# A change to a kernel

A Trainium2 kernel in raw Bass. Each change is traced through the code before it is run; then its result is given, and at the end why.

## The inputs

From the reference program:

~~~python
D_MODEL = 1024
BATCH = 1
SEQ = 512
DEPTH = 1
HEAD_DIM = 64
NSA_HEADS = 8
NSA_KV_GROUPS = 2
NSA_REP = NSA_HEADS // NSA_KV_GROUPS
SB_HEADS = 8
CMP_BLOCK = 32
CMP_STRIDE = 16
CMP_HIDDEN = 2 * HEAD_DIM
SEL_BLOCK = 64
SEL_TOPK = 8
WINDOW = 512
Q_BLOCK = 128
SEL_Q_CHUNK = 64
D_FF = -(-8 * D_MODEL // (3 * 256)) * 256
RMS_EPS = 1e-6
NEG_INF = -1e30
FORCE_PRIORITY = 1e4
ATTN_SCALE = 1.0 / math.sqrt(HEAD_DIM)
NSA_Q_DIM = NSA_HEADS * HEAD_DIM
NSA_KV_DIM = 6 * NSA_KV_GROUPS * HEAD_DIM
NSA_GATE_DIM = 3 * NSA_HEADS
SB_QKV_DIM = 3 * SB_HEADS * HEAD_DIM
MERGE_DIM = 2 * D_MODEL
D_IN = NSA_Q_DIM + NSA_KV_DIM + NSA_GATE_DIM + SB_QKV_DIM + MERGE_DIM
IN_SPLITS = (NSA_Q_DIM, NSA_Q_DIM + NSA_KV_DIM, NSA_Q_DIM + NSA_KV_DIM + NSA_GATE_DIM,
             NSA_Q_DIM + NSA_KV_DIM + NSA_GATE_DIM + SB_QKV_DIM)
PLE_DIM = 256
EPS = 1e-6
GM_WIDTH = 512
GM_GROUPS = 8
GM_CHUNK = 128
HG_HEADS = 4
HG_KEY = 128
HG_VAL = 128
HG_CHUNK = 64
HG_KW = HG_HEADS * HG_KEY
def setup_inputs(seed=0):
    out = dict(first_inputs(seed))
    for name, value in second_inputs(seed + 1).items():
        if name != "x":
            out[name + "_2"] = value
    return out
def setup_inputs(seed=0):
    import zlib
    import numpy as np
    out = dict(_drawn_inputs(seed))
    spreads = {}
    factors = {'cmp_pos_k': 53.061,
     'cmp_pos_v': 7.907,
     'gm_ln_g_2': 23.106,
     'gm_ln_b_2': 41.564,
     'hg_lb_param_2': 21.746,
     'g_ple_2': 6.163}
    for name, (base, spread) in spreads.items():
        noise = np.random.default_rng([zlib.crc32(name.encode()), seed]).standard_normal(out[name].shape)
        drawn = base * np.exp(spread * noise) if base else spread * noise
        out[name] = __import__('jax').numpy.asarray(drawn.astype(out[name].dtype))
    for name, factor in factors.items():
        out[name] = (out[name] * factor).astype(out[name].dtype)
    return out
~~~

## The kernel

This version passes the check below. Parts that the changes do not touch are left out, as marked.

~~~python
from contextlib import ExitStack, contextmanager
import numpy as np
import concourse.bass as bass
from concourse import mybir
ALU = mybir.AluOpType
ACT = mybir.ActivationFunctionType
AX = mybir.AxisListType
F32 = mybir.dt.float32
F32R = mybir.dt.float32r
I32 = mybir.dt.int32
U32 = mybir.dt.uint32
P = 128
# ... lines 13 to 15 left out
NT = T // P
CH = 512
HEADS = 8
# ... lines 19 to 24 left out
NC = 32
# ... lines 26 to 49 left out
        self.after = []
        self.arrived = [0] * (RING + 2)
        self.taken = [0] * (RING + 2)
# ... lines 53 to 67 left out
class Build:
# ... lines 69 to 87 left out
    def sb(self, name, shape, dt=F32):
        return self.ctx.enter_context(self.nc.sbuf_tensor(name, shape, dt))
    def open_work(self):
        self.work = ExitStack()
        self.ctx.callback(self.close_work)
        self.w1flat, self.u_big, self.scr = (
            self.work.enter_context(self.nc.sbuf_tensor(f"{n}_{self.reopened}", [P, k * U], F32, side="right"))
            for n, k in (("w1flat", 8), ("u_big", 13), ("scr", 4)))
        self.reopened += 1
    def open_tail(self):
# ... lines 98 to 100 left out
        def take(name, units, dt=F32):
            return self.work.enter_context(self.nc.sbuf_tensor(f"{name}_tail", [P, units * U], dt, side="right"))
        self.w1flat, self.u_big, self.scr = take("w1flat", 8), take("u_big", 9), take("scr", 3)
# ... lines 104 to 113 left out
    def parts(self, name, shape):
        return self.area.enter_context(self.nc.sbuf_tensor(name, shape, F32R, side="right"))
# ... lines 116 to 129 left out
        self.hTflat = reg
# ... lines 131 to 151 left out
    a, add = b.a, b.ch.add
# ... lines 153 to 174 left out
    b.ch.after[at] = [(LOW, KD), (HIGH, KD)]
# ... lines 176 to 185 left out
        b.c_merge2.append((gates, add(feature_tiles(a[up][0], 0, D), region=next(regions))))
# ... lines 187 to 206 left out
    b.ident = b.sb("ident", [P, P])
# ... lines 208 to 215 left out
def stage_modulation(b):
# ... lines 217 to 222 left out
    loads, x_in, pool_done, cols, cols_out, silu, added, squared, var, root, inv, y_done, turned, raw, summed, mod, mul, ev_a, ev_d = (
        b.sem(f"op_{n}") for n in ("loads", "x", "pool", "cols", "vcol", "silu", "added", "squared", "var", "root", "inv",
                                   "rows", "turn", "raw", "summed", "mod", "mul", "eva", "evd"))
    with ExitStack() as ps_ctx:
        psv, psc = (ps_ctx.enter_context(nc.psum_tensor(f"op_{n}", [P, CH], F32)) for n in ("v", "c"))
        ps = [ps_ctx.enter_context(nc.psum_tensor(f"op_ps{i}", [P, CH], F32)) for i in range(4)]
# ... lines 229 to 241 left out
        def _(pool):
            nc.gpsimd.memset(b.ident[:], 0.0).then_inc(pool_done, 1)
# ... lines 244 to 248 left out
        def _(pe):
            pe.wait_ge(pool_done, 3)
            pe.wait_ge(loads, 16 * (len(VROWS) + len(BY_ROWS)))
            nc.tensor.transpose(psv[:, 0:NV], vrow, b.ident[0:NV, 0:NV]).then_inc(cols, 1)
# ... lines 253 to 255 left out
            for j, c in enumerate(b.c_ada1):
                if j == 2:
                    for k in range(KD):
                        if k >= 4:
                            pe.wait_ge(raw, k - 3)
# ... lines 261 to 264 left out
                        mm.then_inc(turned, 1)
# ... lines 266 to 279 left out
        def _(dve):
# ... lines 281 to 304 left out
            for k in range(0, KD, 2):
                dve.wait_ge(raw, k + 1)
# ... lines 307 to 309 left out
        def _(act):
# ... lines 311 to 319 left out
            for t in range(NT):
                nc.scalar.activation(y[:, t, :], b.x[:, t, :], ACT.Copy, scale=ss[:, t:t + 1]).then_inc(y_done, 1)
            for k in range(KD):
                act.wait_ge(turned, k + 1)
                nc.scalar.copy(b.hT[:, k, :], ps[k % 4][:]).then_inc(raw, 1)
            act.wait_ge(mul, 1)
            for k in range(1, KD, 2):
                act.wait_ge(raw, k + 1)
                nc.scalar.activation(b.hT[:, k, :], b.hT[:, k, :], ACT.Identity, scale=b.mulcol[:, k:k + 1],
                                     bias=b.modcol[:, k:k + 1]).then_inc(ev_a, 1)
def stage_norm(b, name, mul, add, made=None, rows_out=None,
# ... lines 331 to 335 left out
    sq_a, sq_d, var, root, inv, y_a, y_d, turned, ev_a, ev_d, passd = (
# ... lines 337 to 347 left out
    with ExitStack() as ps_ctx:
        ps = [ps_ctx.enter_context(nc.psum_tensor(f"{name}_ps{i}", [P, CH], F32)) for i in range(KD)]
# ... lines 350 to 366 left out
        def _(act):
# ... lines 368 to 376 left out
            for t in range(0, NT, 2):
                nc.scalar.activation(y[:, t, :], b.x[:, t, :], ACT.Copy, scale=ss[:, 4 * passes - 4 + t:4 * passes - 3 + t]).then_inc(y_a, 1)
            for k in range(1, KD, 2):
                act.wait_ge(turned, k + 1)
                nc.scalar.activation(b.hT[:, k, :], ps[k][:], ACT.Identity, scale=mul[:, k:k + 1],
                                     bias=add[:, k:k + 1] if add is not None else 0.0).then_inc(ev_a, 1)
        @block.vector
        def _(dve):
# ... lines 385 to 407 left out
            for k in range(0, KD, 2):
                dve.wait_ge(turned, k + 1)
# ... lines 410 to 416 left out
        def _(pe):
            for t in range(NT):
                pe.wait_ge((y_a, y_d)[t % 2], t // 2 + 1)
                for k in range(KD):
                    mm = nc.tensor.transpose(ps[k][:, t * P:t * P + P], y[:, t, k * P:k * P + P], b.ident[:])
                    if t == NT - 1:
                        mm.then_inc(turned, 1)
def product_T(nc, ps, w, n0, hT, kt):
    for k in range(kt):
        mm = nc.tensor.matmul(ps, w[:, k, n0:n0 + P], hT[:, k, :], start=(k == 0), stop=(k == kt - 1))
# ... lines 427 to 429 left out
        mm = nc.tensor.matmul(ps, hT[:, k, t * P:t * P + P], w[:, k, :],
                              start=start and k == 0, stop=stop and k == kt - 1)
# ... lines 432 to 438 left out
class Parts:
    def __init__(self, b, name, units, release=True, wait=None):
        self.wait_in = wait or b.wait_chunk
        self.b, self.nc, self.units, self.release = b, b.nc, units, release
# ... lines 443 to 449 left out
    def act_h(self, act):
        for k in range(KD):
            self.nc.scalar.copy(self.h[0][:, k, :], self.b.hT[:, k, :]).then_inc(self.h_hi, 1)
# ... lines 453 to 456 left out
    def act_w(self, act, u):
# ... lines 458 to 463 left out
        self.nc.scalar.copy(self.unit(u, 0), v).then_inc(self.hi, 1)
# ... lines 465 to 469 left out
        c, v, last = self.units[u]
# ... lines 471 to 476 left out
    def pe_T(self, pe, u, bank, done=None):
# ... lines 478 to 506 left out
def stage_project1(b):
# ... lines 508 to 510 left out
    b.sqT = b.s_a[:, 4 * T:8 * T].rearrange("p (n t) -> p n t", n=4)
# ... lines 512 to 524 left out
    tiles += [(5, t, "wide", b.sv[:, t, :]) for t in range(4)]
# ... lines 526 to 530 left out
    units, unit_of = [], []
    for i, (c, n0, kind, _) in enumerate(tiles):
# ... lines 533 to 536 left out
        elif kind in ("q", "T", "dup"):
            units.append((b.c_in[c], b.chunk(b.c_in[c])[:, :, n0:n0 + P], False))
    with b.parts_area(), ExitStack() as ps_ctx:
        parts = Parts(b, "p1", units, release=False)
        ps = [ps_ctx.enter_context(nc.psum_tensor(f"p1_ps{i}", [P, CH], F32)) for i in range(NB)]
        block = ps_ctx.enter_context(nc.Block())
        @block.sync
        def _(sp):
            sp.dma_start(b.h_dram, b.hTflat[:]).then_inc(b.h_saved, 16)
# ... lines 546 to 552 left out
        def _(pe):
            for i, (c, n0, kind, _) in enumerate(tiles):
                if i >= NB and not (kind == "wide" and n0):
                    pe.wait_ge((ev_d, ev_a)[i % 2], (i - NB) // 2 + 1)
                bank = ps[i % NB]
                if kind in ("q", "T", "dup"):
                    parts.pe_T(pe, unit_of[i], bank[:])
                elif kind != "wide":
                    w = b.chunk(b.c_in[c])
                    b.wait_chunk(pe, b.c_in[c])
                    n = P if kind == "rows" else 24
                    for t in range(NT):
                        mm = product_rows(nc, bank[:, t * n:t * n + n], b.hT, t, w[:, :, n0:n0 + n], KD)
                elif n0 == 0:
                    for j in range(1, NT):
                        pe.wait_ge((ev_d, ev_a)[(i + j) % 2], (i + j - NB) // 2 + 1)
                    for j in range(4):
                        parts.pe_rows(pe, unit_of[i] + j, [ps[(i + t) % NB] for t in range(NT)], 2 * j)
                if kind in ("rows", "gate"):
# ... lines 572 to 577 left out
        def split_ahead(eng, split, i):
            first = 1 if i == 0 else until(i - 1)
            for u in range(first, until(i)):
                split(eng, u)
        def until(i):
            return len(units) if tiles[i][2] == "wide" else min(unit_of[i] + 2, len(units))
        def move(eng, copy, scaled, i, done):
            _, _, kind, dst = tiles[i]
            bank = ps[i % NB]
            if kind in ("rows", "gate"):
                eng.wait_ge(direct, directs(i))
            else:
                eng.wait_ge(parts.used, len(units) if kind == "wide" else unit_of[i] + 1)
            if kind == "q":
                last = scaled(dst, bank[:])
            elif kind in ("T", "wide"):
                last = copy(dst, bank[:])
            elif kind == "dup":
                for half in range(2):
                    for g in range(2):
                        last = copy(dst[64 * half:64 * half + 64, g, :], bank[64 * g:64 * g + 64, :])
            elif kind == "rows":
                last = copy(dst, bank[:].rearrange("p (t n) -> p t n", t=NT))
            else:
                last = copy(dst[:], bank[:, 0:NT * 24].rearrange("p (t n) -> p t n", t=NT))
# ... lines 603 to 630 left out
        def _(act):
            parts.act_w(act, 0)
            parts.act_h(act)
            for i in range(len(tiles)):
                split_ahead(act, parts.act_w, i)
                if i % 2:
                    move(act, nc.scalar.copy, lambda o, s: nc.scalar.mul(o, s, SCALE), i, ev_a)
def stage_compress(b):
# ... lines 639 to 646 left out
    kp = b.hTflat[:, 0:2 * 1024].rearrange("p (b g m n) -> p b g m n", b=2, g=GROUPS, m=CMP_BLOCK // 2)
    hid = b.hTflat[:, 2048:2048 + 4 * NC].rearrange("p (b g n) -> p b g n", b=2, g=2)
    kc = b.hTflat[:, 2304:2304 + 4 * NC].rearrange("p (o g n) -> p o g n", o=2, g=2)
    vbd = b.hTflat[:, 2560:2560 + 2 * REP * HD].rearrange("p (g n) -> p g n", g=2)
    cs = b.hTflat[:, 3072:4096].rearrange("p (t h n) -> p t h n", t=NT, h=HEADS)
    csum, cfac = (b.hTflat[:, i:i + NT * HEADS].rearrange("p (t h) -> p t h", t=NT) for i in (2432, 2464))
    pTc = b.hTflat[:, 0:2 * NT * P].rearrange("p (t g q) -> p t g q", t=NT, g=2)
    st = b.small
    pool, sel, win, hsum, hact, kcp, kco, dchain, sc, scm, expd, shared, pt, pte, o, gsig, vz = (
        b.sem(f"cmp_{n}") for n in ("pool", "sel", "win", "hsum", "hact", "kcp", "kco", "chain", "sc", "scm",
                                    "exp", "shared", "pt", "pte", "o", "gsig", "vz"))
    slopes = [2.0 ** -(h + 1) for h in range(HEADS)]
    with ExitStack() as ps_ctx:
        def bank(n):
            return ps_ctx.enter_context(nc.psum_tensor(f"cmp_{n}", [P, CH], F32))
        ps_k, ps_h, ps_t, ps_s = bank("k"), bank("h"), [bank("t0"), bank("t1")], [bank("s0"), bank("s1")]
        ps_pos, ps_o = ps_t[0], [bank("o0"), bank("o1"), ps_k, ps_h]
# ... lines 664 to 687 left out
        row_banks = [ps_o[0], ps_o[1], ps_t[1], ps_s[1]]
        @block.tensor
        def _(pe):
            for i in range(2 * KD):
                mm = nc.tensor.matmul(ps_s[0][:, i:i + 1], b.acc2[:, D + i * P:D + i * P + P], b.ones[:, 0:1], start=True, stop=True)
# ... lines 693 to 699 left out
            for i in range(2):
                mm = nc.tensor.transpose(ps_pos[:, 32 * i:32 * i + 32], posr[:, 2 * i * HD:2 * (i + 1) * HD], b.ident[0:32, 0:32])
# ... lines 702 to 718 left out
            for t in range(NT):
                for h in range(HEADS):
                    at = (t * HEADS + h) // 2 * NC
                    mm = nc.tensor.matmul(ps_s[h % 2][:, at:at + NC], b.qT[:, h // 2, t * P:t * P + P],
# ... lines 723 to 725 left out
            for t in range(NT):
                for g in range(2):
                    at = (t % 2 * 2 + g) * P
                    mm = nc.tensor.transpose(ps_t[t // 2][:, at:at + P], cs[:, t, g * REP:(g + 1) * REP, :].rearrange("p h n -> p (h n)"), b.ident[:])
# ... lines 730 to 732 left out
            for n in range(4):
                nc.tensor.matmul(ps_o[n][:], vbd[:, n // 2, n % 2 * P:n % 2 * P + P], pTc[:, :, n // 2, :],
                                 start=True, stop=True).then_inc(o, 1)
        @block.vector
        def _(dve):
            n = [0]
            def link(ins):
                n[0] += 1
                ins.then_inc(vz, 1)
                dve.wait_ge(vz, n[0])
            dve.wait_ge(mod_cols, 1)
            link(nc.vector.tensor_copy(b.modcol[:, 2 * KD:4 * KD], ps_s[0][:, 0:2 * KD]))
# ... lines 745 to 779 left out
            for odd in range(2):
                c = cs[:, :, odd::2, :]
                last = nc.vector.tensor_tensor(c, c, ps_s[odd][:].rearrange("p (t h n) -> p t h n", t=NT, h=HEADS // 2), ALU.add)
            link(last)
            wide = csum.unsqueeze(3).to_broadcast([P, NT, HEADS, NC])
            link(nc.vector.tensor_reduce(csum, cs, AX.X, ALU.max))
            link(nc.vector.tensor_tensor(cs, cs, wide, ALU.subtract))
            nc.vector.sem_inc(dchain, 1)
            dve.wait_ge(expd, 1)
            link(nc.vector.tensor_reduce(csum, cs, AX.X, ALU.add))
            link(nc.vector.reciprocal(cfac, csum))
            link(nc.vector.tensor_tensor(cfac, cfac, b.gate[:].rearrange("p t (h b) -> p t h b", b=3)[:, :, :, 0], ALU.mult))
            link(nc.vector.tensor_scalar(cfac[:, 0, :], cfac[:, 0, :], st[:, 40:41], None, ALU.mult))
            nc.vector.tensor_tensor(cs, cs, cfac.unsqueeze(3).to_broadcast([P, NT, HEADS, NC]), ALU.mult).then_inc(shared, 1)
            for i in range(2):
                dve.wait_ge(pt, i + 1)
                nc.vector.tensor_copy(pTc[:, 2 * i:2 * i + 2], ps_t[i][:].rearrange("p (t g q) -> p t g q", t=2, g=2)).then_inc(pte, 1)
            for n in range(0, 4, 2):
                dve.wait_ge(o, n + 1)
                nc.vector.tensor_copy(b.oa[:, n, :], ps_o[n][:])
        @block.scalar
        def _(act):
            nc.scalar.activation(b.gate[:], b.gate[:], ACT.Sigmoid).then_inc(gsig, 1)
            for i, bank_ in enumerate(row_banks):
                act.wait_ge(mod_rows, i + 1)
                nc.scalar.copy((b.g1row, b.g2row)[i // 2][:, i % 2 * CH:i % 2 * CH + CH], bank_[:]).then_inc(moved_rows, 1)
            act.wait_ge(hsum, 2)
            nc.scalar.activation(hid, ps_h[:, 0:4 * NC].rearrange("p (b g n) -> p b g n", b=2, g=2), ACT.Gelu_apprx_tanh).then_inc(hact, 1)
            act.wait_ge(dchain, 2)
            nc.scalar.activation(cs, cs, ACT.Exp).then_inc(expd, 1)
            for n in range(1, 4, 2):
                act.wait_ge(o, n + 1)
                nc.scalar.copy(b.oa[:, n, :], ps_o[n][:])
def stage_attention(b):
# ... lines 814 to 826 stand in the diff
    shares = pair(b.s_b, 4)
    negm = b.small[:, 0:4].rearrange("p (i e) -> p i e", i=2)
    fac = b.small[:, 24:40].rearrange("p (h b) -> p h b", b=2)
    zero = b.small[:, 41:42]
    (scored, taken, z_taken, p_soft, masked, chain, p_stick, pt_ready, copied, pv, o_moved, fac_made, widened,
     spread, shared, y_made) = (b.sem(f"at_{n}") for n in (
         "scored", "taken", "ztaken", "psoft", "masked", "chain", "pstick", "ptready", "copied", "pv", "omoved", "fac", "wide",
# ... lines 834 to 848 stand in the diff
        ps_s = [banks(f"s{i}", 2) for i in range(2)]
        ps_t = banks("t", 2)
        ps_o = [banks(f"o{i}", 1) for i in range(2)]
        block = ps_ctx.enter_context(nc.Block())
        @block.sync
        def _(sp):
            sp.dma_start(b.reg_a[:], b.h_dram).then_inc(b.h_back, 16)
        @block.tensor
# ... lines 857 to 877 stand in the diff
                        v = b.sv[:, c, h * HD:(h + 1) * HD] if kind == 2 else b.vv[kind][:, c, h // REP * HD:(h // REP + 1) * HD]
                        mm = nc.tensor.matmul(ps_o[n % 2][64 * e:64 * e + 64, 0, kind * P:kind * P + P], v,
                                              turned[i % 2][:, e, c * P:c * P + P], start=(c == 0), stop=(c == t))
                        if c == t:
                            mm.then_inc(pv, 1)
            for s in range(STEPS):
                i = at(s, 0)
# ... lines 885 to 894 stand in the diff
                        ks = b.skT[r, n, 0:k] if kind == 2 else b.kk[kind][r, n // 2, 0:k]
                        nc.tensor.matmul(ps_s[i % 2][:, e, 0:k], q, ks, start=True, stop=True).then_inc(scored, 1)
                t = block_end(s, 6)
                if t is not None:
                    pe.wait_ge(widened, 2 * t + 2)
                    pe.wait_ge(copied, min(s - 3, N))
                    for kind in range(2):
                        for n in range(4):
                            mm = nc.tensor.matmul(ps_t[:, kind, n * P:n * P + P], wide[kind][:, n * P:n * P + P], b.ident[:],
                                                  start=True, stop=True)
                    mm.then_inc(spread, 1)
                    if at(s, 4) is not None:
                        values(at(s, 4))
                    if at(s, 3) is not None:
                        pe.wait_ge(shared, t + 1)
                        turn(at(s, 3))
                else:
                    if at(s, 3) is not None:
                        turn(at(s, 3))
                    if at(s, 4) is not None:
                        values(at(s, 4))
        @block.vector
        def _(dve):
            n_ = [0]
            def link(ins):
                n_[0] += 1
                ins.then_inc(chain, 1)
                dve.wait_ge(chain, n_[0])
# ... lines 923 to 951 stand in the diff
                        last = nc.vector.tensor_tensor_scan(out=left[:, e, 0:k][:, ::-1], data0=w[:, e, 0:k][:, ::-1],
                                                            data1=zero.to_broadcast([P, k]), initial=1.0, op0=ALU.mult, op1=ALU.add)
                    link(last)
                    nc.vector.tensor_tensor(w[:, :, 0:k], left[:, :, 1:k + 1], left[:, :, 0:k], ALU.subtract).then_inc(p_stick, 1)
                t = block_end(s, 2)
                if t is not None:
                    dve.wait_ge(p_soft, 8 * (t + 1))
                    if t:
                        dve.wait_ge(widened, 2 * t)
                    gates = b.gate[:, t, :].rearrange("p (h b) -> p h b", b=3)
                    link(nc.vector.reciprocal(fac, b.rows2[:, t % 2]))
                    nc.vector.tensor_tensor(fac, fac, gates[:, :, 1:3], ALU.mult).then_inc(fac_made, 1)
                t = block_end(s, 7)
# ... lines 965 to 993 stand in the diff
                    if t:
                        act.wait_ge(y_made, t)
                    nc.scalar.copy(shares, ps_t[:]).then_inc(shared, 1)
                i = at(s, 3)
                if i is not None:
                    k = (units[i][0] + 1) * P
                    act.wait_ge(pt_ready, i + 1)
                    if i >= 2:
# ... lines 1002 to 1024 stand in the diff
                t = block_end(s, 3)
                if t is not None:
                    pool.wait_ge(fac_made, t + 1)
                    if t:
                        pool.wait_ge(spread, t)
                    for kind in range(2):
                        nc.gpsimd.tensor_copy(wide[kind].rearrange("p (h d) -> p h d", h=HEADS),
                                              fac[:, :, kind].unsqueeze(2).to_broadcast([P, HEADS, HD])).then_inc(widened, 1)
def stage_turn(b, name, jobs, move=None, reload=False):
    return
def stage_merge(b, name, chunks, yaT, ybT, mT, x_load=None, h_wait=None):
    if chunks is b.c_merge2:
        mixed_merge(b)
        return
    nc = b.nc
    ready, ev, gates, prod, add_ = (b.sem(f"{name}_{n}") for n in ("ready", "ev", "gates", "prod", "add"))
    sg = b.s_ab[:, 16 * U:20 * U].rearrange("p (i g n) -> p i g n", i=2, g=2)
    N = 2 * len(chunks)
    units = [(chunks[i // 2][0], b.chunk(chunks[i // 2][0], j)[:, :, i % 2 * P:i % 2 * P + P], False)
             for i in range(N) for j in range(2)]
    with b.parts_area(), ExitStack() as ps_ctx:
        parts = Parts(b, name, units)
        ps = [[ps_ctx.enter_context(nc.psum_tensor(f"{name}_ps{i}{j}", [P, CH], F32)) for j in range(4)] for i in range(2)]
        block = ps_ctx.enter_context(nc.Block())
        @block.sync
        def _(sp):
            if x_load is not None:
                sp.dma_start(b.x, x_load).then_inc(b.x_back, 16)
            b.load_until(sp, chunks[-1][-1] + 1 + RING)
            if x_load is not None:
                sp.wait_ge(b.x_back, 16)
        @block.tensor
        def _(pe):
            for i in range(N):
# ... lines 1059 to 1074 left out
        def _(act):
            if h_wait is not None:
# ... lines 1077 to 1080 left out
            for i in range(N):
# ... lines 1082 to 1086 left out
                nc.scalar.activation(sg[:, i % 2, 0], ps[i % 2][0][:], ACT.Sigmoid)
                nc.scalar.activation(sg[:, i % 2, 1], ps[i % 2][2][:], ACT.Sigmoid).then_inc(gates, 1)
        @block.vector
        def _(dve):
            if h_wait is not None:
# ... lines 1092 to 1095 left out
            for i in range(N):
# ... lines 1097 to 1103 left out
def stage_rows_out(b, name, srcT, chunks, gate_row=None):
    nc = b.nc
    if chunks is b.c_out2:
# ... lines 1107 to 1110 left out
    with b.parts_area() as area, ExitStack() as ps_ctx:
# ... lines 1112 to 1114 left out
        ps = [ps_ctx.enter_context(nc.psum_tensor(f"{name}_ps{i}", [P, CH], F32)) for i in range(8)]
        block = ps_ctx.enter_context(nc.Block())
        @block.sync
        def _(sp):
            b.load_until(sp, chunks[-1][-1] + 1 + RING)
            if chunks is b.c_out2:
# ... lines 1121 to 1123 left out
                for m, (_, _, c) in zip((4, 5), chunks):
                    r = b.ch.region[c]
                    sp.wait_ge(b.ring_used[r], b.ch.taken[r])
                    load_expert(b, sp, m)
        @block.scalar
        def _(act):
            for k, c, kc, _ in steps:
# ... lines 1131 to 1133 left out
                nc.scalar.copy(s2[0][:, k % STEPS], srcT[:, k, :]).then_inc(s_hi, 1)
                nc.scalar.copy(w2[0][:, k % STEPS], b.chunk(c)[:, kc, :]).then_inc(hi, 1)
# ... lines 1136 to 1151 left out
        def _(dve):
# ... lines 1153 to 1163 left out
            for t in range(NT):
                for h in range(2):
# ... lines 1166 to 1168 left out
                    if gate_row is not None:
# ... lines 1170 to 1176 left out
def stage_ffn_up(b):
# ... lines 1178 to 1180 left out
    units = [(b.c_ffn[i // 2], b.chunk(b.c_ffn[i // 2], j)[:, :, i % 2 * P:i % 2 * P + P], i % 2 == 1 and j == 1)
             for i in range(KF) for j in range(2)]
    with b.parts_area(), ExitStack() as ps_ctx:
        parts = Parts(b, "up", units)
        ps = [[ps_ctx.enter_context(nc.psum_tensor(f"up_ps{i}{j}", [P, CH], F32)) for j in range(2)] for i in range(4)]
# ... lines 1186 to 1216 left out
def stage_project2(b):
    nc = b.nc
    def four(u0, inner):
        return b.s_ab[:, u0 * U:(u0 + 4) * U].rearrange("p (a n) -> p a n", a=4)
    b.gu, b.gv, b.hqT, b.hfT, b.hi, b.hog = (four(4 * i, 4) for i in range(6))
    kinds = [(b.gu, ACT.Gelu_apprx_tanh, False), (b.gv, ACT.Gelu_apprx_tanh, False), (b.hqT, ACT.Silu, True),
             (b.hfT, ACT.Sigmoid, True), (b.hog, ACT.Sigmoid, False), (b.hi, ACT.Copy, False)]
    order = [0, 1, 2, 3, 5, 4]
    ev = b.sem("p2_ev")
    units = [u for j, c in enumerate(b.c_in2) for u in (units_T if kinds[order[j]][2] else units_rows)(b, c)]
# ... lines 1227 to 1233 left out
    with ExitStack() as ps_ctx:
        ps = [ps_ctx.enter_context(nc.psum_tensor(f"p2_ps{i}", [P, CH], F32)) for i in range(8)]
# ... lines 1236 to 1244 left out
        def _(pe):
            for u in range(len(units)):
                bank = ps[u // 4 % 2 * 4:u // 4 % 2 * 4 + 4]
                if kinds[order[u // 4]][2]:
# ... lines 1249 to 1262 left out
        def _(act):
            parts.act_w(act, 0)
            parts.act_h(act)
            for u in range(len(units)):
                parts.act_w(act, u + 1)
                dst, func, tiled = kinds[order[u // 4]]
# ... lines 1269 to 1275 left out
def mixed_merge(b):
# ... lines 1277 to 1281 left out
    def four(reg, u0):
        return reg[:, u0 * U:(u0 + 4) * U].rearrange("p (h t) -> p h t", h=4)
# ... lines 1284 to 1301 left out
    (tri, zeroed, chain, centred, squared, var, root, w_turned, wmask, normed, spatial, gated, a_turned, a_moved,
# ... lines 1303 to 1310 left out
    with ExitStack() as ps_ctx:
# ... lines 1312 to 1331 left out
        def _(pe):
# ... lines 1333 to 1403 left out
            pe.wait_ge(masked, 4)
# ... lines 1405 to 1430 left out
        def _(dve):
            n = [0]
            def link(ins):
                n[0] += 1
                ins.then_inc(chain, 1)
                dve.wait_ge(chain, n[0])
# ... lines 1437 to 1514 left out
            for t in range(2):
# ... lines 1516 to 1518 left out
                last.then_inc(masked, 1)
            merge_a(2)
            for c in range(NCH - 1):
# ... lines 1522 to 1533 left out
                if c in (2, 3):
# ... lines 1535 to 1537 left out
                    last.then_inc(masked, 1)
# ... lines 1539 to 1563 left out
        def _(act):
            def keep(j, n):
                act.wait_ge(parts.used, g0 + 8 * j + n + 1)
                nc.scalar.copy((mT, sgb)[j][:, n, :], F[n % 2][:]).then_inc(moved, 1)
            def sigmoid(j, half):
                act.wait_ge(moved, 8 * j + 4 * half + 4)
                v = (mT, sgb)[j][:, 4 * half:4 * half + 4, :]
                nc.scalar.activation(v, v, ACT.Sigmoid).then_inc(sig, 1)
# ... lines 1572 to 1582 left out
            nc.scalar.activation(st[:, 8:16], st[:, 8:16], ACT.Exp).then_inc(e_done, 1)
# ... lines 1584 to 1597 left out
            nc.scalar.activation(eb, bT, ACT.Exp).then_inc(ebs, 1)
            parts.act_w(act, g0 + 7)
            keep(0, 5)
            nc.scalar.activation(kinv, bT, ACT.Exp, scale=-1.0).then_inc(ends, 1)
            act.wait_ge(kde, 4)
            nc.scalar.activation(fT, fT, ACT.Exp).then_inc(ends, 1)
            for k in range(4):
                act.wait_ge(a_turned, k + 1)
                nc.scalar.copy(turnedT[:, k, :], H[k % 2][:]).then_inc(a_moved, 1)
# ... lines 1607 to 1636 left out
            for k in range(4):
                act.wait_ge(b_turned, k + 1)
                nc.scalar.activation(turnedT[:, k, :], H[4 + k % 2][:], ACT.Copy, scale=norm_g[:, k:k + 1]).then_inc(b_moved, 1)
# ... lines 1640 to 1650 left out
def stage_router(b):
# ... lines 1652 to 1662 left out
    short, keep, listed = Area(b.u_big), Area(b.g1row), Area(b.g2row)
# ... lines 1664 to 1667 left out
    b.share = b.sb("share", [P, SLOTS // P])
# ... lines 1669 to 1676 left out
    eg, sel, both, tt = short.take(NT, EGROUPS), short.take(NT, EXPERTS), short.take(NT + 1, EXPERTS), short.take(2 * NT, EXPERTS)
    (mg, pg, m1, m2, e2, r2, s1), at_rank = (short.take(NT) for _ in range(7)), short.take(2 * NT)
    before, join, zeros, io64 = short.take(P), short.take(NE), short.take(2 * P), short.take(CAP)
# ... lines 1680 to 1690 left out
    logits, joined, turned_in, lg_out, chain, expin, expd, ranks, masks, zero, lists, placed, p_in, p_turned, p_moved = (
        b.sem(f"ro_{n}") for n in ("logits", "joined", "tlogits", "lgout", "chain", "expin", "expd", "ranks", "masks", "zero",
                                   "lists", "placed", "pin", "pturn", "pmoved"))
    b.ple_done, b.ple_out = b.sem("ro_ple"), b.sem("ro_pleout")
    with ExitStack() as ps_ctx:
        ps_l, ps_lt, ps_r, ps_t = (ps_ctx.enter_context(nc.psum_tensor(f"ro_{n}", [P, CH], F32)) for n in ("l", "lt", "r", "t"))
# ... lines 1697 to 1763 left out
        def _(act):
            for k in range(2):
                act.wait_ge(p_turned, k + 1)
                nc.scalar.copy(b.pT[:, k, :], ps_p[k][:]).then_inc(p_moved, 1)
            act.wait_ge(expin, 1)
            nc.scalar.activation(eg, eg, ACT.Exp).then_inc(expd, 1)
            act.wait_ge(expin, 2)
            nc.scalar.activation(e2, e2, ACT.Exp).then_inc(expd, 1)
# ... lines 1772 to 1775 left out
        def _(dve):
            n = [0]
            def link(ins):
                n[0] += 1
                ins.then_inc(chain, 1)
                dve.wait_ge(chain, n[0])
            def wide(v, k):
# ... lines 1783 to 1790 left out
            nc.vector.tensor_tensor(join, b.ident[:, 0:NE], b.ident[:, 64:64 + NE], ALU.add).then_inc(joined, 1)
# ... lines 1792 to 1798 left out
            nc.vector.tensor_tensor(eg, gl, wide(mg, EGROUPS), ALU.subtract).then_inc(expin, 1)
# ... lines 1800 to 1839 left out
        link(nc.vector.scalar_tensor_tensor(out=X, in0=cnt, scalar=float(more), in1=X, op0=ALU.is_gt, op1=ALU.add))
    link(nc.vector.tensor_tensor_scan(out=Xi, data0=X, data1=X, initial=0.0, op0=ALU.add, op1=ALU.bypass))
# ... lines 1842 to 1850 left out
        last = nc.vector.tensor_tensor(b.picks[:, k * NT:(k + 1) * NT, :], b.oh[:, k * NT:(k + 1) * NT, :], over, ALU.mult)
# ... lines 1852 to 1861 left out
    last = [b.ch.region[c] for _, _, c in b.c_out2]
# ... lines 1863 to 1893 left out
        mm = nc.tensor.transpose(ps[k // 4][:, k % 4 * P:k % 4 * P + P], xg[:, k::KD], ident)
# ... lines 1895 to 1897 left out
        last = nc.vector.tensor_tensor(xT[:, 4 * i:4 * i + 4, :], ps[i][:].rearrange("p (k s) -> p k s", k=4),
                                       b.gcol[:, 4 * i:4 * i + 4, :], ALU.mult)
# ... lines 1900 to 1921 left out
        last = nc.scalar.activation(b.y_hi[:, h * CH:(h + 1) * CH], ps[h][:], ACT.Copy, scale=share)
# ... lines 1923 to 1926 left out
        last = nc.vector.scalar_tensor_tensor(out=b.y_lo[:, cols], in0=ps[h][:], scalar=share, in1=b.y_hi[:, cols].bitcast(F32),
                                              op0=ALU.mult, op1=ALU.subtract)
# ... lines 1929 to 1937 left out
def stage_experts(b):
    nc, a = b.nc, b.a
    HOME = 2 * NT
    xfull, turned, xt, h1, h3, silu, hm, h_turned, hmt, y_done, high, low, places, picked, home, added = (
        b.sem(f"ex_{n}") for n in ("x", "turn", "xt", "h1", "h3", "silu", "hm", "hturn", "hmt", "y", "high", "low", "places",
                                   "picked", "home", "added"))
    b.last_in, slots_, scat, chain = b.sem("last_in"), b.sem("ex_slots"), b.sem("ex_scat"), b.sem("ex_chain")
# ... lines 1945 to 1949 left out
    with ExitStack() as ps_ctx:
        ps_x, ps_y = ([ps_ctx.enter_context(nc.psum_tensor(f"ex_{n}{i}", [P, CH], F32)) for i in range(2)] for n in "xy")
        ps_h1, ps_h3, ps_t, ps_c = (ps_ctx.enter_context(nc.psum_tensor(f"ex_{n}", [P, CH], F32)) for n in ("h1", "h3", "t", "c"))
# ... lines 1953 to 1973 left out
        def _(pool):
            for s in range(PAIRS):
                if s:
                    pool.wait_ge(turned, s)
# ... lines 1978 to 1987 left out
        def _(pe):
            def turn(s):
                pe.wait_ge(xfull, 16 * (s + 1))
                turn_rows(nc, ps_x, b.xg, b.ident[:]).then_inc(turned, 1)
            def pair(ps, s, i, ks, cols):
                views = []
                for j in range(2):
                    m = W_AT[s, i, j]
                    wait_expert(b, pe, m)
                    views.append(expert_matrix(b, m)[0])
                return expert_pair(nc, ps, b.hmT if i == 2 else b.xT[:, s % 2], views, ks, KE if i == 2 else KD, cols)
# ... lines 1999 to 2008 left out
            for s in range(PAIRS + 1):
# ... lines 2010 to 2021 left out
                if s < PAIRS:
                    pair(ps_h1, s, 0, range(KD // 2, KD), slice(0, CH)).then_inc(h1, 1)
# ... lines 2024 to 2032 left out
                if s < PAIRS:
                    if s == 0:
                        pe.wait_ge(b.ple_out, 2 * NT)
                    pair(ps_h3, s, 1, range(KD), slice(0, CH)).then_inc(h3, 1)
# ... lines 2037 to 2039 left out
        def _(dve):
            def x_in(s):
                dve.wait_ge(turned, s + 1)
# ... lines 2043 to 2052 left out
            def link(ins):
                n[0] += 1
                ins.then_inc(chain, 1)
                dve.wait_ge(chain, n[0])
# ... lines 2057 to 2059 left out
            for s in range(PAIRS + 1):
# ... lines 2061 to 2068 left out
                if s:
# ... lines 2070 to 2072 left out
                    nc.vector.tensor_copy(b.hmT, ps_t[:].rearrange("p (f s) -> p f s", f=KE)).then_inc(hmt, 1)
                if s + 1 < PAIRS:
                    x_in(s + 1)
                if s:
                    nc.vector.tensor_scalar(b.pick[:], b.place, b.tokf[:, s - 1:s], None, ALU.is_equal).then_inc(picked, 1)
                    dve.wait_ge(high, s)
                    weigh_low(nc, b, ps_y, b.share[:, s - 1:s]).then_inc(low, 1)
            add_all(PAIRS - 1)
        @block.scalar
        def _(act):
# ... lines 2083 to 2085 left out
            for s in range(PAIRS + 1):
# ... lines 2087 to 2091 left out
                if s:
# ... lines 2093 to 2095 left out
                    weigh_high(nc, b, ps_y, b.share[:, s - 1:s]).then_inc(high, 1)
def stage_spill(b):
    nc = b.nc
    HOME = 2 * NT
    wfull, idx, go, xfull, turned, xt, h_done, silu, hm, y_done, high, l_turned, l_out, low, home, added, done = (
# ... lines 2101 to 2105 left out
    with ExitStack() as ps_ctx:
        ps_x, ps_h, ps_y, ps_c = ([ps_ctx.enter_context(nc.psum_tensor(f"sp_{n}{i}", [P, CH], F32)) for i in range(2)] for n in "xhyc")
# ... lines 2108 to 2123 left out
        def _(pool):
            def body(j):
# ... lines 2126 to 2128 left out
                nc.gpsimd.tensor_copy(mine[:, 1:2], b.share[:, bass.ds(j + PAIRS, 1)]).then_inc(idx, 1)
# ... lines 2130 to 2134 left out
        def _(pe):
            def body(j):
# ... lines 2137 to 2142 left out
                turn_rows(nc, ps_x, b.xg, b.ident[:]).then_inc(turned, 1)
# ... lines 2144 to 2154 left out
        def _(dve):
            def body(j):
# ... lines 2157 to 2161 left out
                dve.wait_ge(turned, j + 1)
# ... lines 2163 to 2189 left out
def stage_embedding(b):
# ... lines 2191 to 2193 left out
    units = [(h, b.pg[i][:, :, h * CH:(h + 1) * CH], False) for h in range(2) for i in range(4)]
    with b.parts_area(), ExitStack() as ps_ctx:
        parts = Parts(b, "em", units, release=False, wait=lambda eng, _: eng.wait_ge(b.last_in, 64))
        ps = [ps_ctx.enter_context(nc.psum_tensor(f"em_g{i}", [P, CH], F32)) for i in range(2 * NT)]
# ... lines 2198 to 2203 left out
        def _(act):
            parts.act_w(act, 0)
            parts.act_h(act)
            for u in range(len(units)):
                parts.act_w(act, u + 1)
                if u % 4 == 3:
                    act.wait_ge(parts.used, u + 1)
                    for i in range(u - 3, u + 1):
                        nc.scalar.activation(sg[:, i], ps[i][:], ACT.Sigmoid).then_inc(gate, 1)
# ... lines 2213 to 2326 left out
~~~

## The check

Each version is built for the chip and then run in the instruction-level simulator with its race detector on. The run must end, and the outputs must be finite and agree with the reference within bounds. A version can fail by a data race, a semaphore race, a deadlock, NaN or inf, wrong values, a read of memory that it has not written, or a refusal by the build. The simulator fills memory that was never written with NaN and refuses most reads of bytes that still belong to an earlier tile.

## Change 1, to the kernel above

~~~diff
--- before.py
+++ after.py
@@ -814,13 +814,13 @@
     nc = b.nc
     b.ob = b.oa
     PER = 12
-    units = [(t, n, kind) for t in range(NT) for n in range(4) for kind in range(3)]
+    units = [(t, n, kind) for t in range(NT) for kinds in ((2,), (0, 1)) for n in range(4) for kind in kinds]
     N = len(units)
     STEPS = N + 8
     def pair(reg, u0):
         return reg[:, u0 * U:(u0 + 2) * U].rearrange("p (e k) -> p e k", e=2)
-    keep, turned = ([pair(b.hTflat, u0 + 2 * i) for i in range(2)] for u0 in (0, 4))
-    prob = [pair(b.w1flat, 2 * i) for i in range(3)]
+    turned = [pair(b.hTflat, 4 + 2 * i) for i in range(2)]
+    share = [pair(b.w1flat, 2 * i) for i in range(3)] + [pair(b.hTflat, 2 * i) for i in range(2)]
     raw = b.w1flat[:, 6 * U:8 * U].rearrange("p (b n q) -> p b n q", b=2, n=4)
     left = b.scr[:, 0:2 * U + 2].rearrange("p (e k) -> p e k", e=2)
     wide = [b.scr[:, 2 * U + 2:3 * U + 2], b.u_big[:, 8 * U:9 * U]]
@@ -834,15 +834,16 @@
          "spread", "shared", "y"))
     def at(s, lag):
         return s - lag if 0 <= s - lag < N else None
-    def soft(i):
-        return i // 3 * 2 + i % 3
-    def unit_of(m):
-        return m // 2 * 3 + m % 2
+    softs = [i for i in range(N) if units[i][2] < 2]
+    sticks = [i for i in range(N) if units[i][2] == 2]
+    first = [i for i in range(N) if units[i][2] != 1]
+    def stick(i):
+        return i is not None and units[i][2] == 2
     def block_end(s, lag):
         t = (s - lag + 1) // PER - 1
         return t if (s - lag + 1) % PER == 0 and 0 <= t < NT else None
-    def source(i):
-        return keep[i // 3 % 2] if i % 3 == 2 else prob[soft(i) % 3]
+    def buf(i):
+        return share[i % 5]
     with ExitStack() as ps_ctx:
         def banks(n, k):
             return ps_ctx.enter_context(nc.psum_tensor(f"at_{n}", [P, k, CH], F32))
@@ -857,21 +858,21 @@
         def _(pe):
             def turn(i):
                 t = units[i][0]
-                if i % 3 == 2:
-                    pe.wait_ge(p_stick, i // 3 + 1)
+                if stick(i):
+                    pe.wait_ge(p_stick, sticks.index(i) + 1)
                 else:
-                    pe.wait_ge(p_soft, soft(i) + 1)
+                    pe.wait_ge(p_soft, softs.index(i) + 1)
                 if i:
                     pe.wait_ge(copied, i)
                 for e in range(2):
                     for c in range(t + 1):
-                        mm = nc.tensor.transpose(ps_t[:, e, c * P:c * P + P], source(i)[:, e, c * P:c * P + P], b.ident[:])
+                        mm = nc.tensor.transpose(ps_t[:, e, c * P:c * P + P], buf(i)[:, e, c * P:c * P + P], b.ident[:])
                 mm.then_inc(pt_ready, 1)
             def values(i):
                 t, n, kind = units[i]
                 pe.wait_ge(copied, i + 1)
-                if kind == 0 and 4 * t + n >= 2:
-                    pe.wait_ge(o_moved, 4 * t + n - 1)
+                if i in first and first.index(i) >= 2:
+                    pe.wait_ge(o_moved, first.index(i) - 1)
                 for c in range(t + 1):
                     for e in range(2):
                         h = 2 * n + e
@@ -885,10 +886,10 @@
                 if i is not None:
                     t, n, kind = units[i]
                     if i >= 2:
-                        if (i - 2) % 3 == 2:
-                            pe.wait_ge(z_taken, (i - 2) // 3 + 1)
+                        if stick(i - 2):
+                            pe.wait_ge(z_taken, sticks.index(i - 2) + 1)
                         else:
-                            pe.wait_ge(taken, 2 * soft(i - 2) + 2)
+                            pe.wait_ge(taken, 2 * softs.index(i - 2) + 2)
                     for e in range(2):
                         r, k = slice(64 * e, 64 * e + 64), (t + 1) * P
                         q = (b.sqT if kind == 2 else b.qT)[r, n, t * P:t * P + P]
@@ -923,29 +924,28 @@
             link(nc.vector.memset(zero, 0.0))
             for s in range(STEPS):
                 i = at(s, 0)
-                if i is not None and i % 3 < 2:
+                if i is not None and not stick(i):
                     t, n, kind = units[i]
-                    k, m = (t + 1) * P, soft(i)
-                    if m >= 3:
-                        dve.wait_ge(pt_ready, unit_of(m - 3) + 1)
+                    k, m = (t + 1) * P, softs.index(i)
+                    if i >= 5:
+                        dve.wait_ge(pt_ready, i - 4)
                     if m >= 2:
                         dve.wait_ge(p_soft, m - 1)
                     for e in range(2):
                         dve.wait_ge(scored, 2 * i + e + 1)
-                        nc.vector.tensor_tensor_reduce(out=prob[m % 3][:, e, 0:k], in0=ps_s[i % 2][:, e, 0:k],
+                        nc.vector.tensor_tensor_reduce(out=buf(i)[:, e, 0:k], in0=ps_s[i % 2][:, e, 0:k],
                                                        in1=b.bias[:, 2 * n + e, T - k:T], scale=-1.0, scalar=3e38, op0=ALU.add,
                                                        op1=ALU.min, accum_out=negm[:, m % 2, e:e + 1]).then_inc(taken, 1)
                 i = at(s, 1)
-                if i is not None and i % 3 == 2:
+                if stick(i):
                     t, n, kind = units[i]
-                    k, j = (t + 1) * P, i // 3
-                    w = keep[j % 2]
+                    k, j = (t + 1) * P, sticks.index(i)
+                    w = buf(i)
                     dve.wait_ge(masked, j + 1)
                     if n == 0:
                         if j:
                             dve.wait_ge(p_stick, j)
                         nc.vector.memset(left[:, :, k:k + 1], 1.0)
-                    link(nc.vector.tensor_scalar(w[:, :, 0:k], w[:, :, 0:k], 0.5, 0.5, ALU.mult, ALU.add))
                     if j:
                         dve.wait_ge(p_stick, j)
                     for e in range(2):
@@ -965,29 +965,32 @@
                 if t is not None:
                     q = slice(t * P, t * P + P)
                     dve.wait_ge(shared, t + 1)
-                    dve.wait_ge(o_moved, 4 * (t + 1))
+                    dve.wait_ge(o_moved, 8 * (t + 1))
+                    dve.wait_ge(scored, 2 * PER * (t + 1))
                     link(nc.vector.tensor_tensor(raw, raw, shares.rearrange("p b (n q) -> p b n q", n=4), ALU.mult))
                     link(nc.vector.tensor_tensor(raw[:, 0], raw[:, 0], raw[:, 1], ALU.add))
                     nc.vector.tensor_tensor(b.qT[:, :, q], raw[:, 0], b.oa[:, :, q], ALU.add).then_inc(y_made, 1)
         @block.scalar
         def _(act):
-            nc.scalar.preload_act_table_set("exp_and_others")
             for s in range(STEPS):
                 i = at(s, 0)
-                if i is not None and i % 3 == 2:
-                    k, j = (units[i][0] + 1) * P, i // 3
+                if stick(i):
+                    k, j = (units[i][0] + 1) * P, sticks.index(i)
                     act.wait_ge(scored, 2 * i + 2)
-                    if j >= 2:
-                        act.wait_ge(pt_ready, i - 5)
-                    nc.scalar.activation(keep[j % 2][:, :, 0:k], ps_s[i % 2][:, :, 0:k], ACT.Tanh, scale=-0.5).then_inc(z_taken, 1)
+                    if i >= 5:
+                        act.wait_ge(pt_ready, i - 4)
+                    nc.scalar.activation(buf(i)[:, :, 0:k], ps_s[i % 2][:, :, 0:k], ACT.Sigmoid, scale=-1.0).then_inc(z_taken, 1)
                 i = at(s, 5)
-                if i is not None and i % 3 == 2:
+                if i is not None and units[i][2]:
                     t, n, kind = units[i]
                     act.wait_ge(pv, 2 * i + 2)
-                    if t:
-                        act.wait_ge(y_made, t)
-                    nc.scalar.copy(raw[:, :, n, :], ps_o[n % 2][:, 0, 0:2 * P].rearrange("p (b q) -> p b q", b=2))
-                    nc.scalar.copy(b.sqT[:, n, t * P:t * P + P], ps_o[n % 2][:, 0, 2 * P:3 * P]).then_inc(o_moved, 1)
+                    if kind == 2:
+                        last = nc.scalar.copy(b.sqT[:, n, t * P:t * P + P], ps_o[n % 2][:, 0, 2 * P:3 * P])
+                    else:
+                        if t:
+                            act.wait_ge(y_made, t)
+                        last = nc.scalar.copy(raw[:, :, n, :], ps_o[n % 2][:, 0, 0:2 * P].rearrange("p (b q) -> p b q", b=2))
+                    last.then_inc(o_moved, 1)
                 t = block_end(s, 6)
                 if t is not None:
                     act.wait_ge(spread, t + 1)
@@ -1002,23 +1005,23 @@
                         act.wait_ge(pv, 2 * i - 2)
                     nc.scalar.copy(turned[i % 2][:, :, 0:k], ps_t[:, :, 0:k]).then_inc(copied, 1)
                 i = at(s, 0)
-                if i is not None and i % 3 < 2:
+                if i is not None and not stick(i):
                     t, n, kind = units[i]
-                    k, m = (t + 1) * P, soft(i)
+                    k, m = (t + 1) * P, softs.index(i)
                     if t >= 2 and n == 0:
                         act.wait_ge(fac_made, t - 1)
                     for e in range(2):
                         act.wait_ge(taken, 2 * m + e + 1)
-                        last = nc.scalar.activation(prob[m % 3][:, e, 0:k], prob[m % 3][:, e, 0:k], ACT.Exp, scale=-1.0,
+                        last = nc.scalar.activation(buf(i)[:, e, 0:k], buf(i)[:, e, 0:k], ACT.Exp, scale=-1.0,
                                                     bias=negm[:, m % 2, e:e + 1], accum_out=b.rows2[:, t % 2, 2 * n + e, kind:kind + 1])
                     last.then_inc(p_soft, 1)
         @block.gpsimd
         def _(pool):
             for s in range(STEPS):
                 i = at(s, 0)
-                if i is not None and i % 3 == 2:
-                    t, j = units[i][0], i // 3
-                    own = keep[j % 2][:, :, t * P:t * P + P]
+                if stick(i):
+                    t, j = units[i][0], sticks.index(i)
+                    own = buf(i)[:, :, t * P:t * P + P]
                     pool.wait_ge(z_taken, j + 1)
                     nc.gpsimd.affine_select(out=own, in_=own, compare_op=ALU.is_gt, fill=1.0, base=0,
                                             pattern=[[0, 2], [-1, P]], channel_multiplier=1).then_inc(masked, 1)
~~~

### Trace

1. The hunks in order.
   - Hunk 1: `units` becomes, per `t`, four kind-2 units and then (n,0),(n,1) pairs. `keep` and `prob` give way to five buffers in `share`.
   - Hunk 2: `softs`, `sticks`, `first`, `stick`, `buf` replace the index formulas.
   - Hunk 3: `turn` and `values` get new counts on `p_stick`, `p_soft`, `o_moved`.
   - Hunk 4: waits before `ps_s` is rewritten.
   - Hunk 5: DVE soft and stick parts. The tensor_scalar with 0.5, 0.5 goes, as does its `link`.
   - Hunk 6: the DVE combine waits for `o_moved` 8(t+1) and `scored` 24(t+1). ACT loses the table preload, uses Sigmoid, and moves `ps_o` in two parts.
   - Hunk 7: ACT Exp and Pool mask use `buf(i)`.

2. Numbering. Stick (t,n) is unit 12t+n. Soft (t,n,kind) is unit 12t+4+2n+kind. N is 48 if NT is 4, and PER 12 still fits. `softs` holds 8 per block and `sticks` 4. The names `keep`, `prob`, `source`, `soft`, `unit_of` might survive somewhere; every line of the function that used them is replaced, and the rest of it is printed, so no stale name remains.

3. Space. `share` takes `w1flat` 0:6U and `hTflat` 0:4U. `raw` takes `w1flat` 6U:8U and `turned` takes `hTflat` 4U:8U. These ranges are disjoint and are exactly the old extents, so the DMA into `b.reg_a` meets nothing new.

4. Buffer reuse. Can unit i overwrite `buf(i)` before unit i-5 is transposed? Both writers use `if i >= 5:` and `wait_ge(pt_ready, i - 4)`. PE increments `pt_ready` once per unit in order, on the last transpose, so i=5 waits for 1, unit 0; i=47 waits for 43, unit 42. PE reads unit i-5 only after `p_stick` or `p_soft`, which follow its ACT, Pool and DVE accesses. The first touch of unit i is ACT for a stick and DVE for a soft, so Pool's mask (after `z_taken`) and ACT's Exp (after `taken`) inherit the order. That closes reuse across all four engines.

5. The stick arithmetic. Before: tanh(-z/2), fill 1.0, then 0.5x+0.5. Now `ACT.Sigmoid, scale=-1.0` gives sigmoid(-z), the same function, and fill 1.0 previously mapped to 0.5+0.5=1. Values agree. The operands are PSUM in and SBUF out on ScalarE, as for the Tanh.

6. The removed `link` on DVE. It ordered the tensor_scalar's write against the scan; now the scan reads what Pool and ACT wrote, after `dve.wait_ge(masked, j + 1)`, itself after `z_taken`. The link also stood between `nc.vector.memset(left[:, :, k:k + 1], 1.0)` and the subtract that reads column k. Is that read still ordered? The scans write columns 0:k only, and `link(last)` waits for the second scan's completion before the subtract. The Trainium skill says VectorE's queue is strict FIFO, and a completed later scan means the earlier memset has left the pipe. `wait_ge(p_stick, j)` still protects `left` against the preceding subtract.

7. `ps_s`. PE writes unit i over unit i-2. For a stick i-2 it waits `z_taken` sticks.index+1; for a soft, `taken` 2·softs.index+2. At i=4, unit 2 is stick 2, wait 3. At i=6, unit 4 is soft 0, wait 2. At i=14, unit 12 is stick 4, wait 5. Each count names the reader of that pair of banks.

8. `negm[:, m % 2]` is rewritten after `p_soft` m-1, that is Exp m-2. `rows2[:, t % 2]` is rewritten at t=2, n=0 after `fac_made` 1, when block 0's reciprocal has run. `p_soft` 8(t+1) now ends at unit 12t+11, whose Exp ACT issues in step 12t+11; DVE waits in step 12t+13.

9. `ps_o`. `first` has per block four sticks, then four kind-0 units, so its index f has the parity of n. ACT increments `o_moved` once for each stick and each kind-1 unit, in the same order. PE at f waits f-1, meaning f-2 is out. For unit 4 (f=4) it waits 3: stick 2, same bank. For unit 6 (f=5) it waits 4: stick 3. For unit 12 (f=8) it waits 7: block 0's n=2 pair. Kind 1 shares its bank with kind 0 of the same f, and ACT reads after `pv` 2i+2. A `start` clears bits and leaves data, and finished groups accumulate no further, so no partial sum is lost. No two engines meet in a bank.

10. `raw`, `shares`, `qT`, `sqT`. For t=0 DVE combines after `o_moved` 8, which is unit 11's copy, and `shared` 1. ACT rewrites `raw` for t≥1 only after `y_made` t. The `qT` block is overwritten after `scored` 24(t+1), every score of that block. ACT writes `sqT[:, n, t block]` after that unit's `pv`, hence after its scores; only stick (t,n) reads that block. The stick copy skips `y_made`, but it does not touch `raw`.

11. Deadlock. Could the moved sticks close a cycle? ACT's stick in step s waits `scored` of PE step s and `pt_ready` of PE step s-2. PE's turn of s-3 needs DVE step s-2 or ACT step s-3. `values(s-4)` needs `copied` from ACT step s-1. Its `o_moved` need is at latest unit i-2, moved at ACT step i+3, one before PE's i+4.

12. The block end at s=12t+17: PE waits `widened` 2t+2 (Pool step 12t+14) and `copied` 12t+14 (ACT step 12t+16). ACT first moves unit 12t+12, now a stick, whose `pv` PE issued in step 12t+16. It then waits `spread`, copies, and only then serves lag 3, which PE reaches after `shared`. Pool in step 12t+14 first masks stick 12t+14, needing only `z_taken`, then `fac_made` from DVE step 12t+13. In the tail, s=53 waits min(50,48)=48 copies, reached at step 50, and DVE's last combine is step 54 of 56. Waits point to earlier steps or earlier points of the same step; no cycle.

13. The removed preload. Exp and Sigmoid lie in different table sets, and the wrong set gives silent garbage. The Trainium skill states that the back end puts a load before every activation that needs one. The compress stage's printed ACT stream runs Sigmoid, Gelu and Exp with no preload, so the loads do not hang on that line.

14. Weighing. The riskiest new access is the mixed-engine reuse of five buffers, closed by `wait_ge(pt_ready, i - 4)`; next comes `ps_o` reuse, closed by `first.index(i) - 1`. No fault was found, and a pass is expected.

Verdict before the run: it passes the check (chance of passing: 90 in 100).

### Result

The version passed the check. It also gave the right result on a Trainium2 chip.

## Why change 1 passed

A near version failed with a data race:

~~~text
PsumBankConflict: PSUM bank conflict (core 0): PE WRITE(at_o0) and the earlier Activation READ(at_o0) both use PSUM bank 6, partitions 0-31, and nothing orders them: the earlier instruction is Activation instruction #87 and engine PE is only synchronized with Activation instructions through #86.
Prior Instruction I-2868 : ACT TensorCopy wait:S[at_pv]>=4 out=[dt.float32@w1flat_1_set+3072:[[4096, 128], [512, 2], [1, 128]]] in=[dt.float32@at_o0_set:[[512, 128], [1, 256]]]  update:S[at_softmoved]++1
[cut]
~~~

From that version to this one (the hunks that bear on the fault; 10 others are left out):

~~~diff
--- before.py
+++ after.py
@@ -815,11 +815,11 @@
     b.ob = b.oa
     PER = 12
-    units = [(t, n, kind) for t in range(NT) for n in range(4) for kind in range(3)]
+    units = [(t, n, kind) for t in range(NT) for kinds in ((2,), (0, 1)) for n in range(4) for kind in kinds]
     N = len(units)
     STEPS = N + 8
     def pair(reg, u0):
         return reg[:, u0 * U:(u0 + 2) * U].rearrange("p (e k) -> p e k", e=2)
-    keep, turned = ([pair(b.hTflat, u0 + 2 * i) for i in range(2)] for u0 in (0, 4))
-    prob = [pair(b.w1flat, 2 * i) for i in range(3)]
+    turned = [pair(b.hTflat, 4 + 2 * i) for i in range(2)]
+    share = [pair(b.w1flat, 2 * i) for i in range(3)] + [pair(b.hTflat, 2 * i) for i in range(2)]
     raw = b.w1flat[:, 6 * U:8 * U].rearrange("p (b n q) -> p b n q", b=2, n=4)
     left = b.scr[:, 0:2 * U + 2].rearrange("p (e k) -> p e k", e=2)
@@ -837,4 +837,5 @@
     softs = [i for i in range(N) if units[i][2] < 2]
     sticks = [i for i in range(N) if units[i][2] == 2]
+    first = [i for i in range(N) if units[i][2] != 1]
     def stick(i):
         return i is not None and units[i][2] == 2
@@ -866,11 +867,11 @@
                 for e in range(2):
                     for c in range(t + 1):
-                        mm = nc.tensor.transpose(ps_t[:, e, c * P:c * P + P], source(i)[:, e, c * P:c * P + P], b.ident[:])
+                        mm = nc.tensor.transpose(ps_t[:, e, c * P:c * P + P], buf(i)[:, e, c * P:c * P + P], b.ident[:])
                 mm.then_inc(pt_ready, 1)
             def values(i):
                 t, n, kind = units[i]
                 pe.wait_ge(copied, i + 1)
-                if kind != 1 and 4 * t + n >= 2:
-                    pe.wait_ge((soft_moved, None, stick_moved)[kind], 4 * t + n - 1)
+                if i in first and first.index(i) >= 2:
+                    pe.wait_ge(o_moved, first.index(i) - 1)
                 for c in range(t + 1):
                     for e in range(2):
@@ -987,9 +986,10 @@
                     act.wait_ge(pv, 2 * i + 2)
                     if kind == 2:
-                        nc.scalar.copy(b.sqT[:, n, t * P:t * P + P], ps_o[n % 2][:, 0, 2 * P:3 * P]).then_inc(stick_moved, 1)
+                        last = nc.scalar.copy(b.sqT[:, n, t * P:t * P + P], ps_o[n % 2][:, 0, 2 * P:3 * P])
                     else:
                         if t:
                             act.wait_ge(y_made, t)
-                        nc.scalar.copy(raw[:, :, n, :], ps_o[n % 2][:, 0, 0:2 * P].rearrange("p (b q) -> p b q", b=2)).then_inc(soft_moved, 1)
+                        last = nc.scalar.copy(raw[:, :, n, :], ps_o[n % 2][:, 0, 0:2 * P].rearrange("p (b q) -> p b q", b=2))
+                    last.then_inc(o_moved, 1)
                 t = block_end(s, 6)
                 if t is not None:
~~~

It could most easily have broken at the two `ps_o` banks. All kinds of head pair n write `ps_o[n % 2]`, so PE must not start a group while ACT still reads that bank.

The near version kept kinds 0, 1, 2 together per n. ACT moved the soft pair after kind 1 and the stick separately, on `soft_moved` and `stick_moved`. The message's ACT read waits `S[at_pv]>=4`, which is 2·1+2, so unit 1: block 0, n = 0, kind 1. The unnamed PE write is unit 2, kind 2 of the same pair, in other columns of `at_o0`: the next unit on that bank, unit 6, waits for `soft_moved` 1, which is that read's own increment. Its guard `kind != 1 and 4 * t + n >= 2` is false there. Later sticks would wait only on `stick_moved`, which says nothing of the soft read.

The new `units` order separates sticks from soft pairs. `first` numbers every group, both kinds of move increment `o_moved`, and `pe.wait_ge(o_moved, first.index(i) - 1)` makes PE wait for group f-2, the bank's last user. Kinds 0 and 1 share a group, and ACT reads only after kind 1.

The rule comes from the message and the Trainium skill's PSUM page: two engines may not touch one bank and quadrant unordered, even at different columns.

The trace in hindsight. The forecast was right. Step 9 decided it: groups 4, 5 and 8 wait for `o_moved` 3, 4 and 7, which recount as stick 2, stick 3 and the n = 2 soft pair of block 0, each the bank's previous user. Step 6 infers the memset's completion from a later scan's, and the pass on the chip is consistent with it. Step 14 names the five-buffer reuse as riskiest and `ps_o` second; the near version fell at `ps_o`. The simulator's pass settles the deadlock doubts of steps 11 and 12 for that run; the correct chip result agrees with step 13 on the removed table preload.

To carry over. When a change splits or reorders the moves out of a shared PSUM bank, check for each PE group that its wait counts the move of that bank's last user of any kind, whichever columns it used.
